# A change to a kernel

A Trainium2 kernel in raw Bass. Each change is traced through the code before it is run; then its result is given, and at the end why.

## The inputs

From the reference program:

~~~python
D_MODEL = 1024
BATCH = 1
SEQ = 512
DEPTH = 1
D_RNN = D_MODEL
RNN_BLOCKS = 16
RNN_BLOCK_W = D_RNN // RNN_BLOCKS
CONV_W = 4
LRU_C = 8.0
HEAD_DIM = 64
N_Q_HEADS = D_MODEL // HEAD_DIM
N_KV_HEADS = 4
GQA_GROUP = N_Q_HEADS // N_KV_HEADS
WINDOW = 128
ATTN_BLOCK = WINDOW
ROPE_THETA = 10000.0
Q_W = N_Q_HEADS * HEAD_DIM
KV_W = N_KV_HEADS * HEAD_DIM
D_FF = 4 * D_MODEL
PLE_DIM = 256
NORM_EPS = 1e-6
IN_WIDTHS = [D_RNN, D_RNN, Q_W, KV_W, KV_W, D_MODEL, D_MODEL]
IN_TOTAL = int(sum(IN_WIDTHS))
SPLIT_IDX = [int(v) for v in np.cumsum(IN_WIDTHS)[:-1]]
DEPTH_2 = 2
ROPE_THETA_2 = 500000.0
MAX_POS_OFFSET = 4096
A_HEAD_DIM = 64
A_HEADS = D_MODEL // (2 * A_HEAD_DIM)
A_ROT = A_HEAD_DIM // 4
A_PATTERNS = ((128, 1), (512, 4), (2048, 16))
B_HEADS = D_MODEL // 128
B_Q_LORA = 3 * D_MODEL // 8
B_KV_LORA = D_MODEL // 4
B_NOPE = 64
B_ROPE = 32
B_V = 64
C_HEAD_DIM = 64
C_HEADS = D_MODEL // (2 * C_HEAD_DIM)
C_ROT = C_HEAD_DIM // 4
CONV_WIDTH = 3
Q_BLOCK = 128
def setup_inputs(seed=0):
    out = dict(first_inputs(seed))
    for name, value in second_inputs(seed + 1).items():
        if name != "x":
            out[name + "_2"] = value
    return out
def setup_inputs(seed=0):
    import zlib
    import numpy as np
    out = dict(_drawn_inputs(seed))
    spreads = {}
    factors = {'g_mix': 8.0,
     'conv_b': 3.671,
     'b_rg': 8.0,
     'b_ig': 8.0,
     'q_gain': 8.0,
     'k_gain': 8.0,
     'sinks': 25.058,
     'g_mlp': 3.841,
     'g_ple': 64.0,
     'ab_q_norm_2': 44.296,
     'ab_w_q_up_2': 4.503,
     'ab_kv_norm_2': 64.0,
     'c_subln_2': 26.367,
     'ffn_conv_b_2': 8.0}
    for name, (base, spread) in spreads.items():
        noise = np.random.default_rng([zlib.crc32(name.encode()), seed]).standard_normal(out[name].shape)
        drawn = base * np.exp(spread * noise) if base else spread * noise
        out[name] = __import__('jax').numpy.asarray(drawn.astype(out[name].dtype))
    for name, factor in factors.items():
        out[name] = (out[name] * factor).astype(out[name].dtype)
    return out
~~~

## The kernel

This version passes the check below. Parts that the changes do not touch are left out, as marked.

~~~python
import math
from contextlib import ExitStack
from dataclasses import dataclass
import numpy as np
import concourse.bass as bass
from concourse import mybir
ALU = mybir.AluOpType
ACT = mybir.ActivationFunctionType
AX = mybir.AxisListType
F32 = mybir.dt.float32
F32R = mybir.dt.float32r
I32 = mybir.dt.int32
P = 128
S = 512
D = 1024
KT = D // P
HD = 64
# ... lines 18 to 22 left out
Q_LORA, KV_LORA = 3 * D // 8, D // 4
QL, KVL = Q_LORA // P, KV_LORA // P
B_HEADS, B_NOPE, B_ROPE = D // 128, 64, 32
B_DIM = B_NOPE + B_ROPE
C_HEADS = 8
ALPHA = 4 ** 0.25
RMS_EPS, LN_EPS = 1e-6, 1e-5
# ... lines 30 to 45 left out
MATS = ["ident", "ones", "ones_head", "swap_half", "swap_rot"]
# ... lines 47 to 70 left out
    def up(self, sem, *key, by=1):
        self.count[sem] += by
        if not self.writing:
            assert key not in self.value, key
            self.value[key] = (sem, self.count[sem])
            self.chunk_at[key] = self.chunk
        assert self.value[key] == (sem, self.count[sem]), key
        return self.sems[sem], by
    def at(self, *key):
        while key in self.alias:
# ... lines 81 to 85 left out
    def wait_ge(self, *keys):
        for key in keys:
            sem, value = self.events.at(*key)
            if self.passed.get(sem, 0) < value:
                self.passed[sem] = value
                self.engine.wait_ge(self.events.sems[sem], value)
class Counting:
    def then_inc(self, sem, by):
        return self
    def wait_ge(self, sem, value):
        return self
    def matmul(self, *a, **k):
        return self
    def transpose(self, *a, **k):
        return self
    def activation(self, *a, **k):
        return self
    def tensor_tensor(self, *a, **k):
        return self
    def tensor_scalar(self, *a, **k):
        return self
    def scalar_tensor_tensor(self, *a, **k):
        return self
# ... lines 109 to 127 left out
        self.bank_used, self.bank_open, self.uses = [0] * 8, [False] * 8, 0
        self.turn, self.x_now = {}, [("load", f"x{k}") for k in range(KT)]
        self.stats = {}
    def add(self, kind, *key, **fields):
        self.steps.append(Step(kind, key, **fields))
    def take(self, home, *events):
        before = self.free.get(home, ())
        self.free[home] = events
        return before
    def stat(self, key):
        return self.stats.setdefault(key, len(self.stats))
    def next_of(self, ring, homes):
        self.turn[ring] = self.turn.get(ring, -1) + 1
        return homes[self.turn[ring] % len(homes)]
    def bank(self, first, end, *events):
        b = min((b for b in range(first, end) if not self.bank_open[b]), key=lambda b: self.bank_used[b])
        return b, self.this_bank(b, *events)
    def this_bank(self, b, *events):
        assert not self.bank_open[b]
        self.uses += 1
        self.bank_used[b] = self.uses
        return self.take(("bank", b), *events)
    def later(self, products, fn):
        self.due.append([products, fn])
# ... lines 152 to 175 left out
    def outputs(self, jobs, op, kts, operand, use, frees, together=4):
# ... lines 177 to 185 left out
    def split(self, op, i, home, src, after, free, hi="act", lo="pool", rows=slice(0, P)):
        before = self.take(home, *free)
# ... lines 188 to 202 left out
    for _ in range(n):
# ... lines 204 to 208 left out
def make_plan():
# ... lines 210 to 216 left out
    X = [("x", i) for i in range(8)]
    class Moment:
# ... lines 219 to 221 left out
        def square(self, src, after, tmps):
# ... lines 223 to 227 left out
            else:
                tmp = p.next_of(*tmps)
                before = p.take(tmp, ("accum", self.norm, k))
                p.add("square", self.norm, k, buf=tmp, tmp=src, before=before, before_tmp=after)
                p.add("accum", self.norm, k, buf=self.parts[i], tmp=tmp, before=self.ready[i],
                      before_tmp=(("square", self.norm, k),), arg=("dve", "pool")[i])
                self.ready[i] = (("accum", self.norm, k),)
# ... lines 235 to 258 stand in the diff
            tmp = p.next_of("norm_t", t[0:2])
            p.add("gain", norm, k, n=k, buf=tmp, before=p.take(tmp, ("hi", norm, k), ("lo", norm, k)), before_tmp=(x_event(k),))
            p.free[X[k]] = p.free.get(X[k], ()) + (("gain", norm, k),)
            p.split(norm, k, dst[k], tmp, (("gain", norm, k),), pair_free, lo="dve" if k % 2 else "pool")
        def square(k):
# ... lines 264 to 271 stand in the diff
        p.x_now[n] = ("x", stage, n)
    p.add("logs")
# ... lines 274 to 281 left out
    def rotate(key, src, src_after, dst_op, dst_i, dst_home, dst_free, matrix, s0, s1, first_bank=(0, 2)):
        b, before = p.bank(*first_bank, ("rot_sin", *key))
        p.add("rotate", *key, bank=b, buf=(src, s0, s1), before=src_after, before_bank=before,
              before_tmp=p.take(s0, ("rot_add", *key)) + p.take(s1, ("hi", dst_op, dst_i), ("lo", dst_op, dst_i)),
# ... lines 286 to 289 left out
        b, before = p.bank(0, 2, ("v_lo", *key, len(parts) - 1))
# ... lines 291 to 293 left out
    def qkv_first(g):
# ... lines 295 to 300 left out
        for kind, j in [("k", 0)] + [("q", j) for j in range(4)] + [("v", 0)]:
# ... lines 302 to 309 left out
            p.add("qkv_in", g, kind, j, bank=b, buf=s, before=p.take(s), before_bank=(("tile", name, nt),))
            if kind == "v":
                p.free[s] = (("qkv_in", g, kind, j),)
                continue
            head = (g, kind, j)
# ... lines 315 to 325 stand in the diff
                    rotate(head, s, (("head_scaled", *head),), dst[0], dst[1], dst[2], free, "swap_half", m[6],
                           p.next_of("rot1", t[4:6]))
                p.later(2, scale)
                p.later(4, turn)
# ... lines 330 to 348 left out
        for step in range(width + 2):
# ... lines 350 to 404 left out
        got = p.bank(0, 6, ("xr", n))
# ... lines 406 to 417 left out
        got = p.bank(0, 6, ("gate_a_in", n))
# ... lines 419 to 445 left out
        got = p.bank(0, 6, ("gl_in", n))
# ... lines 447 to 529 left out
    def softmax_map(unit, q, k, rows, probs, turned, mask=False, second=False):
# ... lines 531 to 567 left out
        for kind in ("q", "k", "v"):
# ... lines 569 to 596 left out
    q_mom = Moment("q_lat", [("rstd", 0)])
    kv_mom = Moment("kv_lat", [m[7]])
# ... lines 599 to 612 left out
    def norm_latents():
# ... lines 614 to 618 left out
        for i in range(QL, QL + KVL):
            gain_latent(kv_mom, i, ("kv_norm", i - QL))
            p.split("lat", i, a[i], m[i], (("gain_latent", i),), lat_free(i), lo="pool" if i % 2 else "dve")
            yield
        p.split("lat", kpe, a[kpe], m[kpe], (("kpe_rot",),), (("kpe_copied", 1, 1),), lo="dve", rows=slice(B_NOPE, B_DIM))
# ... lines 624 to 636 stand in the diff
        q_dst, k_dst = qk[2 * (hh % 2)], qk[2 * (hh % 2) + 1]
        free = (("scores", 8 + hh, 3),)
        got = p.bank(0, 2, ("q_up_in", hh))
# ... lines 640 to 642 left out
        got = p.bank(0, 2, ("kv_up_in", hh))
# ... lines 644 to 663 left out
        part, steps = None, 1
# ... lines 665 to 704 left out
    class TokenSums:
        def __init__(self, ln):
            self.ln, self.x = ln, []
        def tile(self, n, made):
# ... lines 709 to 717 left out
            elif n < KT - 1:
                p.add("x_sum", ln, n, n=n, buf=t[0], before=p.take(t[0], ("totals", ln)) if n == 1 else (("x_sum", ln, n - 1),),
                      before_tmp=(self.x[0], made) if n == 1 else (made,))
                p.free[X[n]] = (("ln_square", ln, n), ("x_sum", ln, n))
            else:
                p.free[X[n]] = (("ln_square", ln, n), ("totals", ln))
                self.last = home
            if n > 1:
# ... lines 726 to 735 stand in the diff
        filler = [(n, p.bank(0, 6, ("ple_p", layer, n))) for n in range(n_from, n_from + KT // 2)]
        def project(i):
            n, got = filler[i]
            run(p.products([(tag, tag, n, got)], f"p{layer}", list(range(PLE_KT)), qk[0:2]))
# ... lines 740 to 758 stand in the diff
                p.add("rest_ln", ln, k - 1, n=k - 1, buf=dst[k - 1], arg=op)
            if k in (0, 1):
                evacuate(k + 2)
        p.add("rest_ln", ln, KT - 1, n=KT - 1, buf=dst[KT - 1], arg=op)
# ... lines 763 to 766 left out
    def project_norm(name, layer, op, src, dst_op, dst, dst_free, first):
        stage, ln = f"mix{layer}", f"ln_mix{layer}"
        sums = TokenSums(ln)
        load_p(layer + 1)
        def add(n, b):
            add_to_x(stage, n, b, name, ALPHA)
            if n == KT - 3:
                p.add("logs")
            sums.tile(n, ("x", stage, n))
        for _, _, n, (b, _) in first:
            add(n, b)
        at = len(first)
# ... lines 779 to 782 left out
        gate, up, down, stage = f"ffn_gate{layer}", f"ffn_up{layer}", f"ffn_down{layer}", f"ffn{layer}"
# ... lines 784 to 789 left out
        sums = TokenSums(f"ln_ffn{layer}")
# ... lines 791 to 831 left out
        b, before = p.bank(0, 2, ("lo", "c_vals", hh))
# ... lines 833 to 861 left out
    def diff_values(hh):
        unit = ("c", hh)
        yield from times_values(unit, (("probs", ("c", hh, 1), 3),), t[4 * (hh % 2):4 * (hh % 2) + 4], hh % 2, True, True, [*pt, a[7]],
                                (("diff_out", hh),))
        p.add("diff_out", hh, n=hh, buf=m[4], before=p.take(m[4]))
# ... lines 867 to 877 stand in the diff
        p.later(2, norm)
        yield
    for slot in range(C_HEADS + 2):
        if slot < C_HEADS:
            part, steps = qkv_diff(slot), 3 * KT
        elif slot == C_HEADS:
            p.flush()
            jobs_1, steps_1 = outputs_ahead("c_w_out", "c_att", a, "mix1", 0, ahead_1, 0, 2)
            part, steps = some_of(steps_1, KT), KT
        else:
            jobs_2, steps_2 = outputs_ahead("c_w_out", "c_att", a, "mix1", ahead_1, ahead_1 + ahead_2, 2, 5)
            part = chained(some_of(steps_1, (KT - 2) * ahead_1 - KT), some_of(steps_2, (KT - 2) * ahead_2),
# ... lines 890 to 906 left out
def program(nc, ctx, dram, n_chunks):
    sb = lambda name, shape, dt=F32: ctx.enter_context(nc.sbuf_tensor(name, shape, dt))
# ... lines 909 to 911 left out
    x_sb = sb("x_resid", [P, KT, S])
    a_hi, a_lo = sb("a_hi", [P, KT, S], F32R), sb("a_lo", [P, KT, S], F32R)
    h_hi, h_lo = sb("h_hi", [P, KT, S], F32R), sb("h_lo", [P, KT, S], F32R)
    m_sb = sb("m_tiles", [P, KT, S])
    t_sb = sb("t_tiles", [P, 8, S])
    qk_hi, qk_lo = sb("qk_hi", [P, 4, S], F32R), sb("qk_lo", [P, 4, S], F32R)
    v_hi, v_lo = sb("v_hi", [P, 2, 4, P], F32R), sb("v_lo", [P, 2, 4, P], F32R)
    pt_hi, pt_lo = sb("pt_hi", [P, 3, S], F32R), sb("pt_lo", [P, 3, S], F32R)
# ... lines 920 to 926 stand in the diff
    stats_sb = sb("stats_sb", [P, 48])
    psum = [ctx.enter_context(nc.psum_tensor(f"bank{i}", [P, S], F32)) for i in range(8)]
    ident, ones, ones_head, swap_half, swap_rot = (mats[:, i, :] for i in range(len(MATS)))
    SWAPS = {"swap_half": swap_half, "swap_rot": swap_rot}
    cos_t, sin_t, rstd = cos_sb[:, :], sin_sb[:, :], rstd_sb[:, :]
# ... lines 932 to 934 left out
    q_gain8, lam2, neg_lam, subln, root_warm = small[:, 2:3], small[:, 3:5], small[:, 5:6], small[:, 6:7], small[:, 7:8]
# ... lines 936 to 939 left out
    def col(name, i=0):
        return vec[:, VEC_AT[name] + i:VEC_AT[name] + i + 1]
    def eps_col(eps):
        return small[:, EPS_AT[eps]:EPS_AT[eps] + 1]
    def stat(i):
        return stats_sb[:, 4 * (i % 12):4 * (i % 12) + 4]
    def ap(home):
        name, i = home
        if name == "bank":
            return psum[i][:, :]
        tile = {"t": t_sb, "m": m_sb, "x": x_sb}.get(name)
        if tile is not None:
            return tile[:, i, :]
        return {"cos": cos_t, "sin": sin_t, "rstd": rstd}[name]
# ... lines 954 to 962 left out
    for name in ("mm_done", "act_rounded", "act_value", "w_rounded_act", "w_rounded_dve", "dve_rest", "dve_value",
# ... lines 964 to 966 left out
        events.sems[name] = ctx.enter_context(nc.semaphore(name))
    up = events.up
# ... lines 969 to 975 left out
        key = slot_after[x]
# ... lines 977 to 980 left out
    def tensor_program(q):
# ... lines 982 to 991 left out
        def turned(out, tiles):
            for i, tile in enumerate(tiles):
                done = pe.transpose(out[:, i * P:(i + 1) * P], tile, ident)
            return done
        for s in steps:
            bank = psum[s.bank][:, :]
            if s.kind == "mm":
# ... lines 999 to 1011 left out
                at = slice(j * P, (j + 1) * P)
# ... lines 1013 to 1018 left out
                done = product(bank, (hi[:, at], lo[:, at]), pair(operand[s.i]), s.first, s.last)
                if s.last:
                    done.then_inc(*up("mm_done", "tile", tag, nt))
                    if j == CHUNK_TILES - 1:
                        events.alias["w_used", c] = ("tile", tag, nt)
                elif j == CHUNK_TILES - 1:
                    done.then_inc(*up("mm_done", "w_used", c))
# ... lines 1026 to 1041 stand in the diff
            elif s.kind in ("head_values", "turn_v"):
                q.wait_ge(("load", "mats"), *s.before_bank, *s.before)
                key = s.key if s.kind == "head_values" else ("c", *s.key)
                turned(bank, [ap(s.buf)[:, tt * P:(tt + 1) * P] for tt in range(4)]).then_inc(*up("mm_done", "v_turned", *key))
            elif s.kind == "scores1":
# ... lines 1047 to 1049 left out
                rows, cols, keys = slice(par * HD, (par + 1) * HD), slice(n * P, (n + 1) * P), slice((n + 1) * P - width, (n + 1) * P)
                k_hi, k_lo = pair(("qk", g % 2))
                q.wait_ge(*s.before_bank, ("hi", "k1", g), ("lo", "k1", g))
                for u in range(2):
                    head = 4 * g + 2 * jj + u
# ... lines 1055 to 1059 left out
                    done = pe.matmul(out, q_lo[rows, cols], k_hi[rows, keys], start=False, stop=True)
# ... lines 1061 to 1085 left out
            elif s.kind == "scores2":
# ... lines 1087 to 1090 left out
                cols = slice(qt * P, (qt + 1) * P)
# ... lines 1092 to 1100 left out
            elif s.kind == "turn":
                unit, ct = s.key
                q.wait_ge(*s.before_bank, *s.before)
                turned(bank, [ap(home)[:, ct * P:(ct + 1) * P] for home in s.buf]).then_inc(*up("mm_done", "turned", unit, ct))
            elif s.kind == "pv":
                unit, c = s.key
                values = [("hi", "c_vals", unit[1]), ("lo", "c_vals", unit[1])] if isinstance(unit, tuple) else [("v_lo", "ab", unit, 0)]
                q.wait_ge(*s.before_bank, ("hi", "pt", s.key), ("lo", "pt", s.key), *values)
                vv = s.tmp
                product(psum[7][:, :], (v_hi[:, vv, c, :], v_lo[:, vv, c, :]), pair(s.buf), s.first, s.last
# ... lines 1111 to 1136 stand in the diff
        def round_until(c):
            while chunk_free(chunk[0], c):
                x = chunk[0]
                if rounder.get(x, "act") == "act":
                    hi, _ = slot(slot_of[x])
# ... lines 1142 to 1144 left out
                    act.activation(hi, raw[:, x % RAW_SLOTS, :], ACT.Copy).then_inc(*up("w_rounded_act", "w_hi", x))
# ... lines 1146 to 1150 left out
        for s in steps:
# ... lines 1152 to 1156 left out
            elif s.kind == "gain" and s.key[0] == "mix" and s.n in (0, 4):
                if chunk[0] == s.n // 4:
                    x = chunk[0]
                    q.wait_ge(("load_w", x))
                    act.activation(slot(x)[0], raw[:, x, :], ACT.Copy).then_inc(*up("w_rounded_act", "w_hi", x))
                    chunk[0] += 1
            elif s.kind == "split":
                op, i = s.key
                hi_by, lo_by, rows = s.arg
                if hi_by == "act":
                    q.wait_ge(*s.before_tmp, *s.before)
                    act.activation(pair(s.buf)[0][rows], ap(s.tmp)[rows], ACT.Copy).then_inc(*up("act_rounded", "hi", op, i))
            elif s.kind == "square":
# ... lines 1170 to 1184 stand in the diff
                for i, (k, cols) in enumerate(s.arg):
                    act.activation(v_hi[:, k, :, k * HD:(k + 1) * HD], seen[:, :, cols], ACT.Copy).then_inc(*up("act_rounded", "v_hi", *s.key, i))
            elif s.kind == "scores1":
# ... lines 1188 to 1193 left out
                for u in range(2):
                    part = ap(s.buf)[:, u * 2 * P:u * 2 * P + width]
# ... lines 1196 to 1269 left out
            elif s.kind == "copy_kpe":
                kpe = pair(("a", QL + KVL))
                q.wait_ge(("hi", "lat", QL + KVL), ("lo", "lat", QL + KVL), *s.before)
                for part in range(2):
                    act.activation(pair(s.buf)[part][PE_ROWS], f32(kpe[part][PE_ROWS]), ACT.Copy).then_inc(*up("act_rounded", "kpe_copied", s.n, part))
            elif s.kind == "logs":
                act.preload_act_table_set("natural_log_exp_and_others")
            elif s.kind == "warm_root":
                act.activation(root_warm, eps_col(LN_EPS), ACT.Ln).then_inc(*up("act_value", "warm", *s.key))
            elif s.kind == "ln_square":
# ... lines 1280 to 1292 stand in the diff
                act.activation(pair(s.buf)[0], x_sb[:, k, :], ACT.Identity, bias=col(f"{ln[:-1]}_b", int(ln[-1]) * KT + k)
                               ).then_inc(*up("act_rounded", "hi", s.arg, k))
            elif s.kind == "shift_ln":
                ln, k = s.key
                q.wait_ge(("lo", s.arg, k))
                act.activation(x_sb[:, k, :], x_sb[:, k, :], ACT.Identity, bias=col(f"{ln[:-1]}_b", int(ln[-1]) * KT + k)
                               ).then_inc(*up("act_value", "x", ln, k))
            elif s.kind == "ffn_conv":
                layer, ft = s.key
                q.wait_ge(("tile", f"ffn_gate{layer}", ft), *s.before)
                act.activation(ap(s.buf), bank, ACT.Identity, bias=col("ffn_conv_b", layer * FT2 + ft),
                               scale=col("ffn_conv_w", (layer * 3 + 1) * FT2 + ft)).then_inc(*up("act_value", "ffn_mid", layer, ft))
                q.wait_ge(("ffn_conv", layer, ft))
                act.activation(ap(s.buf), ap(s.buf), ACT.Gelu_apprx_tanh).then_inc(*up("act_value", "ffn_gelu", layer, ft))
            elif s.kind == "rotary":
                ang, n_, _ = s.buf
                q.wait_ge(("wrapped", *s.key), *s.before_tmp)
                act.activation(sin_t, ap(n_), ACT.Sin).then_inc(*up("act_value", "sin_raw", *s.key))
                q.wait_ge(("cos_angle", *s.key))
                act.activation(cos_t, ap(ang), ACT.Sin).then_inc(*up("act_value", "cos", *s.key))
            elif s.kind == "diff_lambda":
                q.wait_ge(("lam_done",))
                act.activation(lam2, lam2, ACT.Exp).then_inc(*up("act_value", "lam_exp"))
            elif s.kind == "diff_out":
                q.wait_ge(("pv", ("c", s.n), 3), *s.before)
                act.activation(ap(s.buf), psum[7][:, :], ACT.Copy).then_inc(*up("act_value", "diff_out", s.n))
# ... lines 1319 to 1327 stand in the diff
                if rounder.get(x, "act") == "dve":
                    hi, _ = slot(slot_of[x])
                    if slot_after[x] is not None:
# ... lines 1331 to 1335 left out
        for s in steps:
# ... lines 1337 to 1341 left out
            elif s.kind == "split":
# ... lines 1343 to 1348 left out
                if lo_by == "dve":
                    q.wait_ge(*s.before_tmp, *s.before, ("hi", op, i))
                    dve.tensor_tensor(lo[rows], ap(s.tmp)[rows], f32(hi[rows]), ALU.subtract).then_inc(*up("dve_rest", "lo", op, i))
            elif s.kind == "gain":
                norm, k = s.key
                gain = {"mix": "g_mix", "mlp": "g_mlp", "ple": "g_ple"}[norm]
                q.wait_ge(("load", "vec"), *s.before_tmp, *s.before)
                dve.tensor_scalar(ap(s.buf), x_sb[:, k, :], col(gain, k), None, ALU.mult).then_inc(*up("dve_value", "gain", norm, k))
# ... lines 1357 to 1371 stand in the diff
                q.wait_ge(("load", "vec"))
                dve.tensor_scalar(q_gain8, col("q_gain"), HD ** -0.5, None, ALU.mult).then_inc(*up("dve_value", "q_gain8"))
            elif s.kind == "qkv_in":
                kind, nt = s.key[1], 4 * s.key[0] + s.key[2] if s.key[1] == "q" else s.key[0]
                q.wait_ge(("tile", "w_" + kind, nt), ("rstd", "mix"), *s.before)
# ... lines 1377 to 1384 stand in the diff
                q.wait_ge(("swapped", *s.key), *table, *s.before_tmp)
                dve.tensor_tensor(ap(s1), bank, sin_t, ALU.mult).then_inc(*up("dve_value", "rot_sin", *s.key))
                q.wait_ge(("rot_sin", *s.key), ("rot_cos", *s.key))
                dve.tensor_tensor(ap(s1), ap(s1), ap(s0), ALU.add).then_inc(*up("dve_value", "rot_add", *s.key))
            elif s.kind == "head_values":
                seen = bank.rearrange("p (t d) -> p t d", t=4)
                for i, (k, cols) in enumerate(s.arg):
                    at = slice(k * HD, (k + 1) * HD)
                    q.wait_ge(("v_hi", *s.key, len(s.arg) - 1))
                    dve.tensor_tensor(v_lo[:, k, :, at], seen[:, :, cols], f32(v_hi[:, k, :, at]), ALU.subtract).then_inc(*up("dve_rest", "v_lo", *s.key, i))
            elif s.kind == "scores1":
# ... lines 1396 to 1400 left out
                head = 8 * g + 4 * par + 2 * jj
# ... lines 1402 to 1408 left out
                dve.tensor_tensor(nm, nm, neg_sink, ALU.min).then_inc(*up("dve_value", "nmax1s", *s.key))
                q.wait_ge(("nmax1s", *s.key))
                dve.tensor_tensor(es, nm, neg_sink, ALU.subtract).then_inc(*up("dve_value", "sink_left", *s.key))
# ... lines 1412 to 1417 left out
                dve.tensor_tensor(z, z, es, ALU.add).then_inc(*up("dve_value", "denom1", *s.key))
# ... lines 1419 to 1423 left out
                    dve.tensor_scalar(part, part, z[:, u:u + 1], None, ALU.mult).then_inc(*up("dve_value", "probs1" if u else "probs1_first", *s.key))
# ... lines 1425 to 1431 left out
                dve.tensor_tensor(ap(s.buf), bank, rstd, ALU.mult).then_inc(*up("dve_value", "gate_b_in", s.n))
            elif s.kind == "lru_decay":
                q.wait_ge(("load", "vec"))
                dve.tensor_scalar(lam_abs, lam_vec, -1.0, None, ALU.mult).then_inc(*up("dve_value", "lam_neg"))
                q.wait_ge(("lam_neg",))
                dve.tensor_tensor(lam_abs, lam_abs, lam_vec, ALU.max).then_inc(*up("dve_value", "lam_abs"))
                q.wait_ge(("lam_e",))
                dve.tensor_scalar(lam_s, lam_e, 2.0, None, ALU.add).then_inc(*up("dve_value", "lam_s0"))
# ... lines 1440 to 1442 left out
                dve.tensor_tensor(lam_s, lam_s, lam_e, ALU.mult).then_inc(*up("dve_value", "lam_s"))
                q.wait_ge(("lam_s",))
                dve.tensor_tensor(lam_s2, lam_s, lam_s, ALU.mult).then_inc(*up("dve_value", "lam_s2"))
# ... lines 1446 to 1448 left out
                    dve.tensor_tensor(lam_acc, lam_acc, lam_s2, ALU.mult).then_inc(*up("dve_value", "lam_mul", i))
                    q.wait_ge(("lam_mul", i))
                    dve.tensor_scalar(lam_acc, lam_acc, 1.0 / (2 * i + 1), None, ALU.add).then_inc(*up("dve_value", "lam_acc", i))
                q.wait_ge(("lam_acc", 0))
                dve.tensor_tensor(lam_acc, lam_acc, lam_s, ALU.mult).then_inc(*up("dve_value", "lam_log"))
                q.wait_ge(("lam_log",))
                dve.tensor_scalar(lam_acc, lam_acc, -2.0 * LRU_C, None, ALU.mult).then_inc(*up("dve_value", "lam_log8"))
                dve.tensor_scalar(c_lru, lam_vec, 0.0, LRU_C, ALU.min, ALU.mult).then_inc(*up("dve_value", "c_low"))
                q.wait_ge(("c_low",))
                dve.tensor_tensor(c_lru, c_lru, lam_acc, ALU.add).then_inc(*up("dve_value", "c_lru"))
# ... lines 1459 to 1461 left out
                dve.tensor_tensor(m_sb[:, n, :], m_sb[:, n, :], bank, ALU.mult).then_inc(*up("dve_value", "attn_gated", n))
# ... lines 1463 to 1466 left out
                dve.tensor_tensor(xr, bank, rstd, ALU.mult).then_inc(*up("dve_value", "xr", n))
# ... lines 1468 to 1474 left out
                dve.tensor_tensor(t_sb[:, 4 + n % 2, :], bank, rstd, ALU.mult).then_inc(*up("dve_value", "gl_in", n))
# ... lines 1476 to 1479 left out
                dve.tensor_tensor(xc, gate_i[par], xc, ALU.mult).then_inc(*up("dve_value", "i_xc", k))
                q.wait_ge(("rec_a", k), ("rec_t", k))
                dve.tensor_tensor(wv, av, av, ALU.mult).then_inc(*up("dve_value", "rec_sq", k))
                q.wait_ge(("rec_sq", k))
                dve.scalar_tensor_tensor(wv, wv, 1.0, gate_i[par], ALU.add, ALU.mult).then_inc(*up("dve_value", "rec_w", k))
# ... lines 1485 to 1488 left out
                dve.tensor_tensor_scan(gate_i[par], t_sb[:, par, :], t_sb[:, 6 + par, :], 0.0, ALU.mult, ALU.add).then_inc(*up("dve_value", "scan", k))
                q.wait_ge(("scan", k), ("gelu", k))
                dve.tensor_tensor(gl, gl, gate_i[par], ALU.mult).then_inc(*up("dve_value", "hr", k))
            elif s.kind == "gate_a":
                q.wait_ge(("tile", "w_gate_a", s.n), *s.before)
                dve.tensor_tensor(t_sb[:, s.n, :], bank, rstd, ALU.mult).then_inc(*up("dve_value", "gate_a_in", s.n))
# ... lines 1495 to 1497 left out
                dve.tensor_tensor(t_sb[:, n, :], t_sb[:, n, :], bank, ALU.mult).then_inc(*up("dve_value", "merge_in", n))
                q.wait_ge(("merge_in", n), ("attn_gated", n))
                dve.tensor_tensor(m_sb[:, n, :], m_sb[:, n, :], t_sb[:, n, :], ALU.add).then_inc(*up("dve_value", "merged", n))
# ... lines 1501 to 1503 left out
                dve.scalar_tensor_tensor(x_sb[:, n, :], x_sb[:, n, :], s.arg, bank, ALU.mult, ALU.add).then_inc(*up("dve_value", "x", stage, n))
            elif s.kind == "relu":
                q.wait_ge(("tile", "w_up", s.n), ("rstd", "mlp"), *s.before)
                dve.scalar_tensor_tensor(ap(s.buf), bank, 0.0, rstd, ALU.max, ALU.mult).then_inc(*up("dve_value", "relu", s.n))
# ... lines 1508 to 1512 left out
                    dve.tensor_tensor(g, bank, rstd, ALU.mult).then_inc(*up("dve_value", "ple_in", layer, n))
                q.wait_ge(("ple_p", layer, n), ("ple_gate", layer, n))
                dve.tensor_tensor(g, m_sb[:, n, :], g, ALU.mult).then_inc(*up("dve_value", "ple_mul", layer, n))
                q.wait_ge(("ple_mul", layer, n), *s.before_tmp)
                dve.tensor_tensor(x_sb[:, n, :], x_sb[:, n, :], g, ALU.add).then_inc(*up("dve_value", "x", f"ple{layer}", n))
# ... lines 1518 to 1561 left out
            elif s.kind == "kv_up":
                q.wait_ge(("tile", "ab_kv_up", s.n), ("rstd", "kv_lat"), *s.before)
                dve.tensor_tensor(ap(s.buf), bank, m_sb[:, 7, :], ALU.mult).then_inc(*up("dve_value", "kv_up_in", s.n))
            elif s.kind == "square_sum":
                ln, n = s.key
                q.wait_ge(("ln_square", ln, n), ("ln_square", ln, 0))
                if n > 1:
                    q.wait_ge(("square_sum", ln, n - 1))
                dve.tensor_tensor(ap(s.buf), ap(s.buf), ap(s.tmp), ALU.add).then_inc(*up("dve_value", "square_sum", ln, n))
            elif s.kind == "center":
# ... lines 1572 to 1590 stand in the diff
                hi, lo = pair(s.buf)
                q.wait_ge(("hi", s.arg, k))
                dve.scalar_tensor_tensor(lo, x_sb[:, k, :], col(f"{ln[:-1]}_b", int(ln[-1]) * KT + k), f32(hi), ALU.add, ALU.subtract
# ... lines 1594 to 1637 left out
            elif s.kind == "diff_lambda":
# ... lines 1639 to 1645 left out
                dve.tensor_tensor(neg_lam, lam2[:, 1:2], lam2[:, 0:1], ALU.subtract).then_inc(*up("dve_value", "lam_diff"))
                q.wait_ge(("lam_diff",))
                dve.tensor_scalar(neg_lam, neg_lam, -LAMBDA_INIT, None, ALU.add).then_inc(*up("dve_value", "neg_lam"))
# ... lines 1649 to 1656 stand in the diff
        def rest(x):
            hi, lo = slot(slot_of[x])
            q.wait_ge(("load_w", x), ("w_hi", x))
            pool.tensor_tensor(lo, raw[:, x % RAW_SLOTS, :], f32(hi), ALU.subtract).then_inc(*up("w_rest", "w_lo", x))
# ... lines 1661 to 1874 left out
~~~

## The check

Each version is built for the chip and then run in the instruction-level simulator with its race detector on. The run must end, and the outputs must be finite and agree with the reference within bounds. A version can fail by a data race, a semaphore race, a deadlock, NaN or inf, wrong values, a read of memory that it has not written, or a refusal by the build. The simulator fills memory that was never written with NaN and refuses most reads of bytes that still belong to an earlier tile. The race detector takes semaphore waits and drains, with what follows from them, as order. Queue order serves between TensorE's matmuls and transposes, except in the row-tile case below; on another engine it does not order a compute instruction's write after an earlier compute instruction's read, whatever the distance. It also counts as data races, when nothing orders them, two engines on one PSUM bank and 32-partition quadrant, reads included; two matmuls from different row tiles of one tiling mode into one bank and quadrant; and two Pool instructions in which different Q7 cores both read or both write the same 16 partitions, the cores being counted from each operand's start partition. A wait on an engine's compute instruction covers its earlier compute instructions. Most reads of SBUF or PSUM bytes last written under another tensor's name are refused, padding included.

## Change 1, to the kernel above

~~~diff
--- before.py
+++ after.py
@@ -235,24 +235,13 @@
                 return ("square", self.norm, k)
             self.ready[i] = (("square", self.norm, k),)
             return ("square", self.norm, k)
-        def root(self, got, scale, eps, per_head=False, over=1):
+        def root(self, got, scale, eps, per_head=False, out=None, frees=(), over=1, step=None):
             b, before = got
-            inv = p.next_of("inv", [("inv", i) for i in range(4)])
-            p.bank_open[b] = True
-            p.take(self.parts[0], ("bcast", self.norm))
             p.add("sums", self.norm, n=2 if per_head else 1, bank=b, buf=tuple(self.parts), before=sum(self.ready, ()),
                   before_bank=before)
-            p.add("root", self.norm, n=2 if per_head else 1, bank=b, buf=inv, tmp=self.parts[0],
-                  before=p.take(inv, ("spread", self.norm)), before_tmp=(("sums", self.norm),), arg=(scale, eps, over))
-        def bcast(self, b):
-            p.add("bcast", self.norm, bank=b, tmp=self.parts[0])
-            p.bank_open[b] = False
-    def rstd_from(mom, got, out, frees, scale, eps, over=1):
-        mom.root(got, scale, eps, over=over)
-        def end():
-            mom.bcast(got[0])
-            p.add("rstd", mom.norm, bank=got[0], buf=out, before=p.take(out, *frees))
-        return end
+            p.take(self.parts[0], *(frees if out is None else (("rstd", self.norm),)))
+            p.add("root", self.norm, bank=b, buf=out or self.parts[0], tmp=self.parts[0], before=p.take(out, *frees) if out else (),
+                  before_tmp=p.take(step, ("rstd", self.norm)) if step else (), arg=(scale, eps, over, step))
     def rms_norm(norm, dst, x_event, pair_free, rstd_free):
         mom = Moment(norm, [t[4], t[5]])
         def tile(k):
@@ -264,8 +253,7 @@
             done = mom.square(X[k], (x_event(k),), ("norm_s", t[2:4]))
             p.free[X[k]] = p.free.get(X[k], ()) + (done,)
         def finish():
-            end = rstd_from(mom, (7, p.this_bank(7, ("rstd", norm))), ("rstd", 0), rstd_free, 1.0 / D, RMS_EPS)
-            p.later(3, end)
+            mom.root((7, p.this_bank(7, ("log", norm))), 1.0 / D, RMS_EPS, out=("rstd", 0), frees=rstd_free)
         return tile, square, finish
     def add_to_x(stage, n, b, tag, scale=1.0):
         p.add("add_x", stage, n, n=n, bank=b, before=p.take(X[n]) + (p.x_now[n],), before_bank=(("tile", tag, n),), arg=scale)
@@ -315,11 +303,10 @@
             mom = Moment(("head", *head), [p.next_of("head_sq", m[3:5])])
             mom.square(s, (("qkv_in", *head),), None)
             def norm(mom=mom, s=s, kind=kind, j=j, head=head):
-                got = (2, p.this_bank(2, ("head_scaled", *head)))
-                mom.root(got, 1.0 / HD, RMS_EPS, per_head=True)
+                got = (2, p.this_bank(2, ("rstd" if kind == "k" else "log", mom.norm)))
+                mom.root(got, 1.0 / HD, RMS_EPS, per_head=True, frees=(("head_scaled", *head),), step=m[5] if kind == "k" else None)
                 def scale():
-                    mom.bcast(2)
-                    p.add("head_scale", *head, bank=2, buf=s, before_bank=(("bcast", mom.norm),))
+                    p.add("head_scale", *head, buf=s, tmp=mom.parts[0], before=(("rstd", mom.norm),))
                 def turn():
                     dst = ("k1", g, qk[g % 2]) if kind == "k" else ("q", 4 * g + j, h[4 * g + j])
                     free = (("scores1", g, 7, 1),)
@@ -624,13 +611,10 @@
         p.free[m[kpe]] = (("hi", "lat", kpe), ("lo", "lat", kpe))
         yield
         yield
-        got_q, got_kv = p.bank(0, 2, ("rstd", "q_lat")), p.bank(0, 2, ("rstd", "kv_lat"))
-        ends = [rstd_from(q_mom, got_q, ("rstd", 0), (("q_up_in", 7),), 1.0 / Q_LORA, RMS_EPS, over=B_DIM),
-                rstd_from(kv_mom, got_kv, m[7], (("kv_up_in", 7),), 1.0 / KV_LORA, RMS_EPS)]
+        q_mom.root(p.bank(0, 2, ("rstd", "q_lat")), 1.0 / Q_LORA, RMS_EPS, frees=(("q_up_in", 7),), over=B_DIM, step=m[6])
+        kv_mom.root(p.bank(0, 2, ("rstd", "kv_lat")), 1.0 / KV_LORA, RMS_EPS, frees=(("kv_up_in", 7),), step=m[6])
         yield
         yield
-        for end in ends:
-            end()
         p.add("root_table", before=(("rstd", "q_lat"), ("kpe_rot",)))
         yield
     def qkv_latent(hh):
@@ -726,10 +710,8 @@
                 p.add("square_sum", ln, n - 1, n=n - 1, buf=t[1], tmp=self.before)
             self.before = home
     def layer_norm(ln, sums, layer, n_from, op, dst, dst_free):
-        centered, scaled = (tuple((what, ln, k) for k in range(KT)) for what in ("centered", "scaled"))
-        p.add("totals", ln, bank=7, before_bank=p.this_bank(7, *centered), buf=(t[0], t[1]), tmp=sums.last,
-              before=p.this_bank(6, *scaled), before_tmp=(sums.x[KT - 1],))
-        inv = p.next_of("inv", [("inv", i) for i in range(4)])
+        p.add("totals", ln, bank=7, before_bank=p.this_bank(7, *(("centered", ln, k) for k in range(KT))), buf=(t[0], t[1]),
+              tmp=sums.last, before=p.this_bank(6, ("var", ln)), before_tmp=(sums.x[KT - 1],))
         def center(k):
             p.add("center", ln, k, n=k, bank=7, before=p.take(X[k]) + (p.x_now[k],))
         tag = f"w_ple_proj{layer}"
@@ -740,19 +722,18 @@
         def evacuate(i):
             n, got = filler[i]
             p.add("ple_p", layer, n, n=n, bank=got[0], buf=m[n], before=p.take(m[n], ("ple_mul", layer, n)))
+        p.add("ln_root", ln, bank=6, i=7, buf=t[6], before=p.take(t[6], *(("scaled", ln, k) for k in range(KT))))
         center(0)
-        p.add("ln_root", ln, bank=6, buf=inv, tmp=t[6], before=p.take(inv, ("spread", ln)), before_tmp=p.take(t[6], ("rstd", ln)))
         center(1)
         center(2)
         project(0)
         project(1)
-        p.add("ln_turn", ln, bank=6, tmp=t[6])
         evacuate(0)
         evacuate(1)
         project(2)
         project(3)
         for k in range(KT):
-            p.add("scale_ln", ln, k, n=k, bank=6, buf=dst[k], before=p.take(dst[k], *dst_free), arg=op)
+            p.add("scale_ln", ln, k, n=k, tmp=t[6], buf=dst[k], before=p.take(dst[k], *dst_free), arg=op)
             if k + 3 < KT:
                 center(k + 3)
             if k > 0:
@@ -867,11 +848,9 @@
         mom = Moment(("sub", hh), [m[5]])
         mom.square(m[4], (("diff_out", hh),), None)
         def norm():
-            got = p.bank(5, 7, ("sub_scaled", hh))
-            mom.root(got, 1.0 / P, LN_EPS)
+            mom.root(p.bank(5, 7, ("log", mom.norm)), 1.0 / P, LN_EPS, frees=(("sub_scaled", hh),))
             def scale():
-                mom.bcast(got[0])
-                p.add("sub_scale", hh, n=hh, bank=got[0], buf=m[4])
+                p.add("sub_scale", hh, n=hh, buf=m[4], tmp=m[5], before=(("rstd", mom.norm),))
                 p.split("c_att", hh, a[hh], m[4], (("sub_scaled", hh),), (("tile", "c_w_out", 7),))
                 p.free[m[4]] = (("hi", "c_att", hh), ("lo", "c_att", hh))
             p.later(5, scale)
@@ -920,7 +899,6 @@
     mask = sb("mask", [P, S + 3 * P])
     cos_sb, sin_sb = sb("cos_sb", [P, S]), sb("sin_sb", [P, S])
     rstd_sb = sb("rstd_sb", [P, S])
-    inv_sb = sb("inv_sb", [P, 4, 3, 8])
     vec = sb("vec", [P, N_VEC])
     mats = sb("mats", [P, len(MATS), P])
     small = sb("small", [P, 128])
@@ -1026,16 +1004,10 @@
             elif s.kind == "round_by":
                 by = s.arg
             elif s.kind == "sums":
-                cols = ones_head[:, 0:P:HD] if s.n == 2 else ones[:, 0:1]
                 q.wait_ge(("load", "mats"), *s.before_bank, *s.before)
-                for tt in range(4):
-                    for i, part in enumerate(s.buf):
-                        done = pe.matmul(bank[:, tt * s.n:(tt + 1) * s.n], ap(part)[:, tt * P:(tt + 1) * P], cols,
-                                         start=i == 0, stop=i == len(s.buf) - 1)
+                for i, part in enumerate(s.buf):
+                    done = pe.matmul(bank, ones_head if s.n == 2 else ones, ap(part), start=i == 0, stop=i == len(s.buf) - 1)
                 done.then_inc(*up("mm_done", "sums", *s.key))
-            elif s.kind == "bcast":
-                q.wait_ge(("spread", *s.key))
-                turned(bank, [ap(s.tmp)[:, tt * P:(tt + 1) * P] for tt in range(4)]).then_inc(*up("mm_done", "bcast", *s.key))
             elif s.kind == "rotate":
                 q.wait_ge(("load", "mats"), *s.before_bank, *s.before)
                 pe.matmul(bank, SWAPS[s.arg[0]], ap(s.buf[0]), start=True, stop=True).then_inc(*up("mm_done", "swapped", *s.key))
@@ -1111,26 +1083,14 @@
                         ).then_inc(*up("mm_done", "pv", unit, c))
             elif s.kind == "totals":
                 ln, = s.key
-                var = psum[6]
-                def columns(at, tile, start=False, stop=False):
-                    for tt in range(4):
-                        done = pe.matmul(var[:, at + tt:at + tt + 1], tile[:, tt * P:(tt + 1) * P], ones[:, 0:1],
-                                         start=start and tt == 0, stop=stop and tt == 3)
-                    return done
                 q.wait_ge(("load", "mats"), *s.before_bank, ("x_sum", ln, KT - 2))
                 pe.matmul(bank, ones, ap(s.buf[0]), start=True, stop=False)
-                q.wait_ge(*s.before)
-                columns(0, ap(s.buf[0]), start=True)
-                q.wait_ge(("square_sum", ln, KT - 2))
-                columns(4, ap(s.buf[1]))
+                q.wait_ge(*s.before, ("square_sum", ln, KT - 2))
+                pe.matmul(psum[6][:, :], ones, ap(s.buf[1]), start=True, stop=False)
                 q.wait_ge(*s.before_tmp)
                 pe.matmul(bank, ones, x_sb[:, KT - 1, :], start=False, stop=True).then_inc(*up("mm_done", "x_total", ln))
-                columns(0, x_sb[:, KT - 1, :])
                 q.wait_ge(("ln_square", ln, KT - 1))
-                columns(4, ap(s.tmp), stop=True).then_inc(*up("mm_done", "totals", ln))
-            elif s.kind == "ln_turn":
-                q.wait_ge(("spread", *s.key))
-                turned(bank, [ap(s.tmp)[:, tt * P:(tt + 1) * P] for tt in range(4)]).then_inc(*up("mm_done", "rstd", *s.key))
+                pe.matmul(psum[6][:, :], ones, ap(s.tmp), start=False, stop=True).then_inc(*up("mm_done", "totals", ln))
     def scalar_program(q):
         act = q.engine
         chunk = [0]
@@ -1170,15 +1130,11 @@
                 q.wait_ge(*s.before, *s.before_tmp)
                 act.activation(ap(s.buf), ap(s.tmp), ACT.Square).then_inc(*up("act_value", "square", *s.key))
             elif s.kind == "root":
-                scale, eps, over = s.arg
-                log, inv = inv_sb[:, s.buf[1], 0, 0:4 * s.n], inv_sb[:, s.buf[1], 1, 0:4 * s.n]
-                q.wait_ge(("eps",), *s.before_tmp, *s.before)
-                act.activation(log, bank[:, 0:4 * s.n], ACT.Ln, bias=eps_col(eps * over), scale=scale * over).then_inc(*up("act_value", "log", *s.key))
-                q.wait_ge(("log", *s.key))
-                act.activation(inv, log, ACT.Exp, scale=-0.5).then_inc(*up("act_value", "inverse", *s.key))
-            elif s.kind == "rstd":
-                q.wait_ge(("bcast", *s.key), *s.before)
-                act.activation(ap(s.buf), bank, ACT.Copy).then_inc(*up("act_value", "rstd", *s.key))
+                scale, eps, over, step = s.arg
+                q.wait_ge(("eps",), ("sums", *s.key))
+                act.activation(ap(s.tmp), bank, ACT.Ln, bias=eps_col(eps * over), scale=scale * over).then_inc(*up("act_value", "log", *s.key))
+                q.wait_ge(("log", *s.key), *s.before)
+                act.activation(ap(s.buf), ap(s.tmp), ACT.Exp, scale=-0.5).then_inc(*up("act_value", "rstd" if step is None else "inverse", *s.key))
             elif s.kind == "head_values":
                 seen = bank.rearrange("p (t d) -> p t d", t=4)
                 q.wait_ge(("v_turned", *s.key), ("zero_v",), *s.before_tmp)
@@ -1280,13 +1236,10 @@
                 q.wait_ge(*s.before, *s.before_tmp)
                 act.activation(ap(s.buf), x_sb[:, s.n, :], ACT.Square).then_inc(*up("act_value", "ln_square", *s.key))
             elif s.kind == "ln_root":
-                var, inv, log = (inv_sb[:, s.buf[1], i, 0:4] for i in range(3))
-                q.wait_ge(("totals", *s.key), *s.before)
-                act.activation(var, bank[:, 0:4], ACT.Square, scale=1.0 / D).then_inc(*up("act_value", "mean_square", *s.key))
                 q.wait_ge(("var", *s.key))
-                act.activation(log, var, ACT.Ln, bias=eps_col(LN_EPS)).then_inc(*up("act_value", "log", *s.key))
+                act.activation(ap(s.buf), ap(s.buf), ACT.Ln, bias=eps_col(LN_EPS)).then_inc(*up("act_value", "log", *s.key))
                 q.wait_ge(("log", *s.key))
-                act.activation(inv, log, ACT.Exp, scale=-0.5).then_inc(*up("act_value", "inverse", *s.key))
+                act.activation(ap(s.buf), ap(s.buf), ACT.Exp, scale=-0.5).then_inc(*up("act_value", "rstd", *s.key))
             elif s.kind == "scale_ln":
                 ln, k = s.key
                 q.wait_ge(("scaled", ln, k), *s.before)
@@ -1319,9 +1272,6 @@
     def vector_program(q):
         dve = q.engine
         chunk = [0]
-        def spread(out, step, inv, n):
-            wide = [part.unsqueeze(2).to_broadcast([P, n, S // n]) for part in (step, inv)]
-            return dve.scalar_tensor_tensor(out.rearrange("p (g d) -> p g d", g=n), wide[0], 1.5, wide[1], ALU.add, ALU.mult)
         def round_until(c):
             while chunk_free(chunk[0], c):
                 x = chunk[0]
@@ -1357,15 +1307,15 @@
             elif s.kind == "accum" and s.arg == "dve":
                 q.wait_ge(*s.before, *s.before_tmp)
                 dve.tensor_tensor(ap(s.buf), ap(s.buf), ap(s.tmp), ALU.add).then_inc(*up("dve_value", "accum", *s.key))
-            elif s.kind == "root":
-                scale, eps, over = s.arg
-                inv, tmp = inv_sb[:, s.buf[1], 1, 0:4 * s.n], inv_sb[:, s.buf[1], 2, 0:4 * s.n]
-                q.wait_ge(("inverse", *s.key))
-                dve.scalar_tensor_tensor(tmp, bank[:, 0:4 * s.n], eps / scale, inv, ALU.add, ALU.mult).then_inc(*up("dve_value", "newton", *s.key))
+            elif s.kind == "root" and s.arg[3] is not None:
+                scale, eps, over, _ = s.arg
+                inv, tmp = ap(s.buf), ap(s.arg[3])
+                q.wait_ge(("inverse", *s.key), *s.before_tmp)
+                dve.scalar_tensor_tensor(tmp, bank, eps / scale, inv, ALU.add, ALU.mult).then_inc(*up("dve_value", "newton", *s.key))
                 q.wait_ge(("newton", *s.key))
                 dve.scalar_tensor_tensor(tmp, tmp, -0.5 * scale * over, inv, ALU.mult, ALU.mult).then_inc(*up("dve_value", "newton_step", *s.key))
                 q.wait_ge(("newton_step", *s.key))
-                spread(ap(s.tmp), tmp, inv, 4 * s.n).then_inc(*up("dve_spread", "spread", *s.key))
+                dve.scalar_tensor_tensor(inv, tmp, 1.5, inv, ALU.add, ALU.mult).then_inc(*up("dve_value", "rstd", *s.key))
             elif s.kind == "constants":
                 q.wait_ge(("load", "sinks"))
                 dve.tensor_scalar(sinks, sinks, -1.0, None, ALU.mult).then_inc(*up("dve_value", "neg_sinks"))
@@ -1377,8 +1327,8 @@
                 dve.tensor_tensor(ap(s.buf), bank, rstd, ALU.mult).then_inc(*up("dve_value", "qkv_in", *s.key))
             elif s.kind == "head_scale":
                 gain = q_gain8 if s.key[1] == "q" else col("k_gain")
-                q.wait_ge(*s.before_bank, ("square", ("head", *s.key), 0), ("q_gain8",))
-                dve.scalar_tensor_tensor(ap(s.buf), ap(s.buf), gain, bank, ALU.mult, ALU.mult).then_inc(*up("dve_value", "head_scaled", *s.key))
+                q.wait_ge(*s.before, ("square", ("head", *s.key), 0), ("q_gain8",))
+                dve.scalar_tensor_tensor(ap(s.buf), ap(s.buf), gain, ap(s.tmp), ALU.mult, ALU.mult).then_inc(*up("dve_value", "head_scaled", *s.key))
             elif s.kind == "rotate":
                 _, s0, s1 = s.buf
                 table = [("load", "rope1")] if s.key[0] in (0, 1) else [("sin", "a" if s.key[0] == "ab_" else "c")]
@@ -1572,19 +1522,17 @@
                 q.wait_ge(("x_total", s.key[0]), *s.before)
                 dve.scalar_tensor_tensor(x_sb[:, s.n, :], bank, -1.0 / D, x_sb[:, s.n, :], ALU.mult, ALU.add).then_inc(*up("dve_value", "centered", *s.key))
             elif s.kind == "ln_root":
-                var, inv, tmp = (inv_sb[:, s.buf[1], i, 0:4] for i in range(3))
+                var, mean_bank = ap(s.buf), psum[s.i][:, :]
+                q.wait_ge(("x_total", *s.key), *s.before)
+                dve.tensor_scalar(var, mean_bank, 1.0 / D, None, ALU.mult).then_inc(*up("dve_value", "mean", *s.key))
+                q.wait_ge(("mean", *s.key))
+                dve.tensor_tensor(var, var, var, ALU.mult).then_inc(*up("dve_value", "mean_square", *s.key))
                 q.wait_ge(("totals", *s.key), ("mean_square", *s.key))
-                dve.scalar_tensor_tensor(var, bank[:, 4:8], 1.0 / D, var, ALU.mult, ALU.subtract).then_inc(*up("dve_value", "var", *s.key))
-                q.wait_ge(("inverse", *s.key))
-                dve.scalar_tensor_tensor(tmp, var, LN_EPS, inv, ALU.add, ALU.mult).then_inc(*up("dve_value", "newton", *s.key))
-                q.wait_ge(("newton", *s.key))
-                dve.scalar_tensor_tensor(tmp, tmp, -0.5, inv, ALU.mult, ALU.mult).then_inc(*up("dve_value", "newton_step", *s.key))
-                q.wait_ge(("newton_step", *s.key), *s.before_tmp)
-                spread(ap(s.tmp), tmp, inv, 4).then_inc(*up("dve_spread", "spread", *s.key))
+                dve.scalar_tensor_tensor(var, bank, 1.0 / D, var, ALU.mult, ALU.subtract).then_inc(*up("dve_value", "var", *s.key))
             elif s.kind == "scale_ln":
                 ln, k = s.key
                 q.wait_ge(("rstd", ln), ("centered", ln, k))
-                dve.scalar_tensor_tensor(x_sb[:, k, :], x_sb[:, k, :], col(f"{ln[:-1]}_g", int(ln[-1]) * KT + k), bank, ALU.mult, ALU.mult
+                dve.scalar_tensor_tensor(x_sb[:, k, :], x_sb[:, k, :], col(f"{ln[:-1]}_g", int(ln[-1]) * KT + k), ap(s.tmp), ALU.mult, ALU.mult
                                          ).then_inc(*up("dve_value", "scaled", ln, k))
             elif s.kind == "rest_ln":
                 ln, k = s.key
@@ -1649,8 +1597,8 @@
                 dve.tensor_scalar(subln, col("subln"), 1.0 - LAMBDA_INIT, None, ALU.mult).then_inc(*up("dve_value", "subln"))
             elif s.kind == "sub_scale":
                 hh = s.n
-                q.wait_ge(("bcast", ("sub", hh)), ("square", ("sub", hh), 0), ("subln",))
-                dve.scalar_tensor_tensor(ap(s.buf), ap(s.buf), subln, bank, ALU.mult, ALU.mult).then_inc(*up("dve_value", "sub_scaled", hh))
+                q.wait_ge(*s.before, ("square", ("sub", hh), 0), ("subln",))
+                dve.scalar_tensor_tensor(ap(s.buf), ap(s.buf), subln, ap(s.tmp), ALU.mult, ALU.mult).then_inc(*up("dve_value", "sub_scaled", hh))
     def pool_program(q):
         pool = q.engine
         chunk = [0]
~~~

### Trace

1. The diff, hunk by hunk.
- `Moment.root` drops the `inv` ring, `bcast` and `rstd_from`. It gains `out`, `frees` and `step`. The log goes to `parts[0]`.
- `rms_norm.finish` uses bank 7, freed by `("log", norm)`, with output ("rstd",0).
- Heads use bank 2. `k` takes m[5] as its Newton buffer; `q` has no Newton step.
- Latents use banks 0-1, results in place, with m[6] as the Newton buffer.
- `layer_norm` puts its variance in t[6] and reads banks 6 and 7. `ln_turn` goes, and `ln_root` moves before `center(0)`.
- The sub norm uses m[5] and banks 5-6, freed by the log.
- `inv_sb` is removed.
- PE: `sums` and `totals` become full 128x512 products; `bcast` and `ln_turn` go.
- ACT and DVE: `root`, `ln_root`, `head_scale`, `scale_ln` and `sub_scale` change, and `spread` and its increments go.

2. PE `sums`: `pe.matmul(bank, ones_head if s.n == 2 else ones, ap(part), ...)`. The stationary operand is [128,128] F32, the moving operand [128,512] F32, and the output 512 fp32 = 2048 bytes, exactly one bank. The Trainium skill's PSUM page gives that limit. With two parts (t[4], t[5]), i=0 starts and i=1 stops. With one part both flags hold. The old columns 0 and 64 of `ones_head` served as the two head selectors; the full matrix is used as the broadcast form, and its definition is left out. The output now carries the sum already on every partition, so the removed transposes lose no needed broadcast.

3. Root without `step`, norm "mix". ACT waits `("sums", *s.key)`, reads bank 7, writes t[4] and increments `("log","mix")`. The key is one element, so `("log", norm)` matches. It then waits the log and `*s.before`, and writes rstd. May t[4] be overwritten while `sums` still reads it? The `sums` wait closes that. May a later user overwrite t[4] during Exp? `p.take(self.parts[0], ... ("rstd", self.norm))` registers the Exp. Bank 7 is read only by Ln, so freeing it at the log is sufficient. The DVE branch is `s.kind == "root" and s.arg[3] is not None`, so it does not read the bank here.

4. Could Exp's earlier placement make ACT wait on a later step? `before=p.take(out, *frees)` returns the frees of the preceding rstd use. For "mlp" those are reads of the mix rstd, whose products feed the x tiles being normalised; for "ple" they are `relu` reads, which feed x likewise. Those steps come earlier. No cycle shows.

5. Root with `step`, head (g,"k",0). ACT writes Ln then Exp in place in m[3] or m[4] and increments `inverse`. DVE waits `inverse` and the m[5] frees, reads bank 2 into m[5] (`newton`), waits, rewrites m[5] (`newton_step`), waits, and writes inv with `rstd`. Each read-after-write and write-after-read has its wait. Is bank 2 released too soon? `"rstd" if kind == "k" else "log"` gives the DVE event for k, after the Newton read. For q only ACT reads. ACT and DVE reads of the bank are ordered through `log`, then `inverse`. m[5] is handed on by `p.take(step, ("rstd", self.norm))`. No DVE instruction takes two PSUM inputs.

6. `head_scale`: `before=(("rstd", mom.norm),)`, reading `mom.parts[0]`. `mom.norm` is ("head",g,kind,j), one key element, matching `up(..., *s.key)`. For q the Exp increments `"rstd" if step is None`; for k the DVE does, so exactly one engine increments each key. The square wait protects in-place s. The part is freed by `("head_scaled", *head)`. Could the next square on the ring m[3:5] wait on a scale planned after it? The old code freed the part by `bcast`, emitted inside the same `scale` callback, so the plan position is unchanged. The ring has two parts, and scale and turn fall due 2 and 4 products after norm, against eight products per tile. The delay of `norm` itself is left out.

7. Latents. `q_mom` has part ("rstd",0), and `out is None`, so `buf = parts[0]` and `ap` maps it to rstd. kv uses m[7], which `kv_up` still reads as `m_sb[:, 7, :]`. Two Newton chains share m[6]: q's take registers `("rstd","q_lat")`, and kv's `before_tmp` then returns it, so kv's first write waits for q's last read. Both banks are freed by rstd, after the DVE reads. The algebra for q: Ln(over·(scale·x+eps)), and tmp = -0.5·scale·over·(x+eps/scale)·inv², then (tmp+1.5)·inv. With over = 96 this is the right step. `root_table` waits rstd of q_lat, a DVE event whose waits point at earlier steps, and ACT has already issued kv's Exp.

8. `totals`. Bank 7 accumulates t[0] and x7; bank 6 accumulates t[1] and the last square. Interleaved groups sit in different banks, so `first_mm` on one does not clear the other's bits, by the Trainium skill's PSUM page. Bank 6's first write follows `*s.before`.

9. `ln_root`. DVE waits `x_total` and the t[6] frees, reads bank 7 through `i=7`, writes mean, waits, squares, waits `totals`, reads bank 6 and writes var. PE may be writing bank 6 during the bank-7 read, but these are separate banks. ACT waits `var`, then Ln and Exp in t[6] with the log wait between. `before_bank` for bank 7 is `centered`; those DVE instructions come after the mean read, and a wait on them covers it. Bank 6 is freed by `var`, its only reader. Is `center(0)` after `ln_root` a cycle? DVE needs PE totals there and the t[6] frees, which come from earlier steps, and PE totals need nothing from this norm's center. Closed.

10. `scale_ln` waits `("rstd", ln)`, now incremented on `act_value`, and reads t[6] for k=0, 3 and 7 alike. t[6] is freed by the eight `scaled` events, so no later taker overwrites it before k=7. ACT's Identity still waits `scaled`. The filler products use qk and banks 0-5, not t[6].

11. Sub norm, hh=0 and hh=7. m[5] holds square, log and Exp. `sub_scale` waits `("rstd", ("sub",hh))`, reads m[5], and `("sub_scaled", hh)` frees it. The bank is freed by `("log", mom.norm)`, after ACT's only read. The split waits `sub_scaled`.

12. Names. Steps without `bank` already pass through `bank = psum[s.bank]` (split, square), so `head_scale` without a bank builds. `i` and `tmp` are existing fields. Keys `mean`, `mean_square`, `log` and `inverse` are unique by norm or ln. SBUF use shrinks by 4·3·8·4 = 384 bytes per partition. The semaphore list is partly left out; the newly used names are printed ones.

13. Values. Newton is gone for mix, mlp, ple, q heads, sub and the layer norms. The Trainium skill's ScalarE page measures Exp at up to 165 ULP, about 2e-5 relative. A common rstd error on mix largely cancels in the later head norms. The q-head error scales a logit row: with gains near 8·8 and sqrt(64) a logit near 500 could move by 0.01 at the table bound. k and the latents keep the correction. A layer-norm output moves by 2e-5. The tolerance is not printed, so this is the remaining risk.

14. Weighing. No unordered access, cycle, illegal operand or unwritten read was found. The riskiest new access is DVE's Newton read of bank 2 after ACT's read, closed by `q.wait_ge(("inverse", *s.key), *s.before_tmp)` and the bank freed by `rstd`. Second is the shared m[6], closed by the `p.take(step, ...)` chain. Lost precision in the q heads ranks as the only possible failure. The forecast is a pass.

Verdict before the run: it passes the check (chance of passing: 84 in 100).

### Result

The version passed the check. It also gave the right result on a Trainium2 chip.

## Why change 1 passed

A near version failed with a data race:

~~~text
RaceCondition: Single-core race (core 0)
WRITE(m_tiles) without proper synchronization with prior op READ(m_tiles) which is DVE instruction #963, but this WRITE is only synchronized with DVE instructions through #962.
Prior Instruction I-17438 : DVE TensorScalarPtr wait:S[dve_value]>=718 out=[dt.float32@rstd_sb_set:[[512, 128], [1, 512]]] in=[dt.float32@m_tiles_set+3072:[[4096, 128], [1, 512]], 1.5, dt.float32@rstd_sb_set:[[512, 128], [1, 512]]] op0=AluOpType.add reverse0=False op1=AluOpType.mult reverse1=False apply_transpose=False is_tensor_scalar_addr=False is_scalar_tensor_tensor=True is_tensor_tensor_scan=False negate_second_output=False  update:S[dve_value]++1
[cut]
~~~

From that version to this one:

~~~diff
--- before.py
+++ after.py
@@ -242,5 +242,5 @@
             p.take(self.parts[0], *(frees if out is None else (("rstd", self.norm),)))
             p.add("root", self.norm, bank=b, buf=out or self.parts[0], tmp=self.parts[0], before=p.take(out, *frees) if out else (),
-                  arg=(scale, eps, over, step))
+                  before_tmp=p.take(step, ("rstd", self.norm)) if step else (), arg=(scale, eps, over, step))
     def rms_norm(norm, dst, x_event, pair_free, rstd_free):
         mom = Moment(norm, [t[4], t[5]])
@@ -304,6 +304,6 @@
             mom.square(s, (("qkv_in", *head),), None)
             def norm(mom=mom, s=s, kind=kind, j=j, head=head):
-                got = (2, p.this_bank(2, ("log", mom.norm)))
-                mom.root(got, 1.0 / HD, RMS_EPS, per_head=True, frees=(("head_scaled", *head),))
+                got = (2, p.this_bank(2, ("rstd" if kind == "k" else "log", mom.norm)))
+                mom.root(got, 1.0 / HD, RMS_EPS, per_head=True, frees=(("head_scaled", *head),), step=m[5] if kind == "k" else None)
                 def scale():
                     p.add("head_scale", *head, buf=s, tmp=mom.parts[0], before=(("rstd", mom.norm),))
@@ -1311,5 +1311,5 @@
                 scale, eps, over, _ = s.arg
                 inv, tmp = ap(s.buf), ap(s.arg[3])
-                q.wait_ge(("inverse", *s.key))
+                q.wait_ge(("inverse", *s.key), *s.before_tmp)
                 dve.scalar_tensor_tensor(tmp, bank, eps / scale, inv, ALU.add, ALU.mult).then_inc(*up("dve_value", "newton", *s.key))
                 q.wait_ge(("newton", *s.key))
~~~

The latent norms are the easiest place to break. Both pass `step=m[6]`, and each Newton chain runs on DVE. It writes `tmp`, rewrites it, then reads it in `dve.scalar_tensor_tensor(inv, tmp, 1.5, inv, ALU.add, ALU.mult)`. The kv chain's first write must follow q's last read.

The rule comes from the check's statement: on engines other than TensorE, queue order does not order a compute instruction's write after an earlier compute instruction's read. Here `before_tmp=p.take(step, ("rstd", self.norm))` gives kv the event `("rstd", "q_lat")`, and `q.wait_ge(("inverse", *s.key), *s.before_tmp)` waits on it before the write.

The near version lacks both, so m[6] is neither claimed nor waited for. Its message fits: instruction #963 reads `m_tiles_set+3072`, which is 6 tiles of 512, hence m[6], with 1.5 and `rstd_sb`. This is q_lat's last Newton instruction. The unordered write is synchronised only through #962. The message does not print that writer; it is likely kv's `newton` write.

The other new hand-overs also hold: bank 2 is released for k heads by `rstd`, after DVE's read, and t[6] is released only by the eight `scaled` events. With the Newton step gone from the other norms, the values stayed within bounds in the check, and the chip run also gave the right result.

The trace in hindsight. The forecast was right. Step 7 decided it: it saw that both chains share m[6] and that kv's wait covers q's last read. Step 14 placed that second, behind the bank 2 read, though it is the hand-over whose loss the near run shows. Recounted: 4·3·8·4 = 384 bytes, and 165 ULP is about 2e-5. The result settles step 13's open doubt about dropping Newton from the q heads and layer norms. Step 2 rested on the left-out definition of `ones_head`, step 4 on left-out frees, step 6 on the left-out delay of `norm`, and step 12 on a left-out part of the vector loop.

To carry over. When two chains on one DVE queue come to share a scratch tile, check that the second chain's first write waits for the completion event of the first chain's last read, and that the tile is claimed in the plan.
